# A change to a kernel

A Trainium2 kernel in Tile. Each change is traced through the code before it is run; then its result is given, and at the end why.

## The inputs

From the reference program:

~~~python
D_MODEL = 1024
BATCH = 1
SEQ = 2048
DEPTH = 1
DEC_BATCH = 1
DEC_SEQ = 32
PAST_LEN = 1024
CHUNK = 64
SB_HEADS = 8
SB_HEAD_DIM = 64
SB_WIDTH = SB_HEADS * SB_HEAD_DIM
SB_BLOCK = 128
RW_HEADS = 8
RW_HEAD_DIM = 64
RW_WIDTH = RW_HEADS * RW_HEAD_DIM
DECAY_LORA = 64
AAA_LORA = 64
GATE_LORA = 160
RW_SHIFT_WIDTH = 3 * RW_WIDTH + DECAY_LORA + AAA_LORA + GATE_LORA
PROJ_WIDTH = 3 * SB_WIDTH + RW_SHIFT_WIDTH
FFN_HIDDEN = -(-8 * D_MODEL // (3 * 256)) * 256
RMS_EPS = 1e-6
GN_EPS = 64e-5
DECAY_SCALE = math.exp(-0.5)
kernel_name = 'hybrid_stickbreak_rwkv7_stream_step'
_drawn_inputs = setup_inputs
def setup_inputs(seed: int = 0) -> dict:
    key = jax.random.key(seed)
    ks = jax.random.split(key, 26)
    nrm = lambda i, shape, scale: scale * jax.random.normal(ks[i], shape, jnp.float32)
    L = DEPTH
    return {
        'x_prompt': nrm(0, (BATCH, SEQ, D_MODEL), 1.0),
        'x_sample': nrm(1, (DEC_BATCH, DEC_SEQ, D_MODEL), 1.0),
        'cache_k': nrm(2, (L, DEC_BATCH, PAST_LEN, SB_HEADS, SB_HEAD_DIM), 1.0),
        'cache_v': nrm(3, (L, DEC_BATCH, PAST_LEN, SB_HEADS, SB_HEAD_DIM), 1.0),
        'state_wkv': nrm(4, (L, DEC_BATCH, RW_HEADS, RW_HEAD_DIM, RW_HEAD_DIM), 0.3),
        'state_shift': nrm(5, (L, DEC_BATCH, 1, RW_SHIFT_WIDTH), 1.0),
        'norm_mix_g': 1.0 + nrm(6, (L, D_MODEL), 0.02),
        'w_in': nrm(7, (L, D_MODEL, PROJ_WIDTH), D_MODEL ** -0.5),
        'mu_shift': jax.random.uniform(ks[8], (L, RW_SHIFT_WIDTH), jnp.float32),
        'w0': nrm(9, (L, RW_WIDTH), 0.5),
        'w_decay_up': nrm(10, (L, DECAY_LORA, RW_WIDTH), 0.1 * DECAY_LORA ** -0.5),
        'a0': nrm(11, (L, RW_WIDTH), 0.1),
        'w_aaa_up': nrm(12, (L, AAA_LORA, RW_WIDTH), 0.1 * AAA_LORA ** -0.5),
        'w_gate_up': nrm(13, (L, GATE_LORA, RW_WIDTH), GATE_LORA ** -0.5),
        'k_k': 0.85 + nrm(14, (L, RW_WIDTH), 0.02),
        'k_a': 1.0 + nrm(15, (L, RW_WIDTH), 0.02),
        'r_k': nrm(16, (L, RW_HEADS, RW_HEAD_DIM), 0.1),
        'ln_x_w': 1.0 + nrm(17, (L, RW_WIDTH), 0.02),
        'ln_x_b': nrm(18, (L, RW_WIDTH), 0.02),
        'w_out': nrm(19, (L, D_MODEL, D_MODEL), D_MODEL ** -0.5),
        'norm_ffn_g': 1.0 + nrm(20, (L, D_MODEL), 0.02),
        'w_gate': nrm(21, (L, D_MODEL, FFN_HIDDEN), D_MODEL ** -0.5),
        'w_up': nrm(22, (L, D_MODEL, FFN_HIDDEN), D_MODEL ** -0.5),
        'w_down': nrm(23, (L, FFN_HIDDEN, D_MODEL), FFN_HIDDEN ** -0.5),
        'norm_final_g': 1.0 + nrm(24, (D_MODEL,), 0.02),
    }
def setup_inputs(seed=0):
    import zlib
    import numpy as np
    out = dict(_drawn_inputs(seed))
    spreads = {}
    factors = {'w_decay_up': 5.176,
     'k_k': 64.0,
     'k_a': 2.72,
     'ln_x_w': 8.0,
     'ln_x_b': 8.0,
     'norm_ffn_g': 4.481,
     'norm_final_g': 8.138,
     'cache_k': 3.085}
    for name, (base, spread) in spreads.items():
        noise = np.random.default_rng([zlib.crc32(name.encode()), seed]).standard_normal(out[name].shape)
        drawn = base * np.exp(spread * noise) if base else spread * noise
        out[name] = jnp.asarray(drawn.astype(out[name].dtype))
    for name, factor in factors.items():
        out[name] = (out[name] * factor).astype(out[name].dtype)
    return out
~~~

## The kernel

This version passes the check below. Parts that the changes do not touch are left out, as marked.

~~~python
import math
from contextlib import ExitStack, contextmanager
import concourse.bass as bass
import concourse.tile as tile
from concourse import mybir
from concourse.masks import make_identity
from concourse._compat import with_exitstack
F32 = mybir.dt.float32
F32R = mybir.dt.float32r
AF = mybir.ActivationFunctionType
ALU = mybir.AluOpType
AX = mybir.AxisListType
PSUM = bass.MemoryType.PSUM
DRAM = bass.MemoryType.DRAM
P = 128
# ... lines 16 to 21 left out
H = 8
# ... lines 23 to 27 left out
CH = 64
NCH = TP // CH
MX = 768
# ... lines 31 to 42 left out
def kernel_body(ctx: ExitStack, tc: tile.TileContext, x_prompt, x_sample, cache_k, cache_v,
# ... lines 44 to 49 left out
    PE, ACT, DVE, POOL, SP = nc.tensor, nc.scalar, nc.vector, nc.gpsimd, nc.sync
# ... lines 51 to 72 left out
    const = ctx.enter_context(tc.tile_pool(name="const", bufs=1))
    ident = const.tile([P, P], F32, name="ident")
    make_identity(nc, ident)
    neghalf = const.tile([P, H], F32, name="neghalf")
    POOL.memset(neghalf, -0.5)
# ... lines 78 to 80 left out
    POOL.tensor_copy(identr, ident)
# ... lines 82 to 91 left out
        (eng or DVE).tensor_tensor(lo, src, f32(hi), ALU.subtract)
    def rms_rstd(pool, ss, n, scale):
        r = pool.tile([P, 1], F32, tag="rstd", name="rstd", bufs=6)
        POOL.tensor_scalar(ss[:n], ss[:n], scale, 1e-6, ALU.mult, ALU.add)
        POOL.tensor_tensor(r[:n], ss[:n], neghalf[:n, 0:1], ALU.pow)
        return r
    with tc.tile_pool(name="pa0", bufs=1) as pe, tc.tile_pool(name="pa1", bufs=1) as pa, \
            tc.tile_pool(name="pa2", bufs=2) as pb, tc.tile_pool(name="pa3", bufs=1, side="right") as pr, \
            tc.tile_pool(name="psA", bufs=5, space=PSUM) as psA, \
            tc.tile_pool(name="psT", bufs=3, space=PSUM) as psT:
        def r4(name):
            return pe.tile([P, D], F32, tag="r4", name=name, bufs=2)
        def x4(name):
            return pr.tile([P, D], F32, tag="x", name=name, bufs=4)
        gb = pe.tile([P, D], F32, name="gb")
        xready = {}
        def prep_x(sb, T0, ti, n):
            xt = x4("xt")
            SP.dma_start(xt[:n], xP[T0 + ti * P:T0 + ti * P + n, :] if n == P else xS)
            ss = pb.tile([P, 1], F32, tag="ss", name="ss", bufs=6)
            junk = pe.tile([P, D], mybir.dt.bfloat16, tag="junk", name="junk", bufs=1)
            ACT.activation(junk[:n], xt[:n], AF.Square, accum_out=ss[:n])
            xready[sb, ti] = (xt, rms_rstd(pb, ss, n, 1.0 / D), n)
        def norm_x(sb, ti):
            xt, rstd, n = xready[sb, ti]
            if rstd is not None:
                DVE.scalar_tensor_tensor(xt[:n], xt[:n], rstd[:n], gb[:n], ALU.mult, ALU.mult)
                xready[sb, ti] = (xt, None, n)
            return xt
        for ti in range(2):
            prep_x(0, 0, ti, P)
            if ti == 1:
                SP.dma_start(gb, norm_mix_g.to_broadcast([P, D]))
        rows = r4("prow")[:, 0:P]
        DVE.memset(rows, 0.0)
        R_MU, R_ST, R_W0, R_A0, R_KK, R_KA, R_RK, R_PV, R_VE = 0, 15, 30, 34, 38, 42, 46, 50, 64
        cols = pe.tile([P, P], F32, name="pcols")
        def load_rows():
            SP.dma_start(rows[R_MU:R_MU + 14, :], mu_shift[0, 0:1792].rearrange("(r p) -> r p", p=P))
            SP.dma_start(rows[R_MU + 14:R_MU + 15, 0:32], mu_shift[0:1, 1792:1824])
            SP.dma_start(rows[R_ST:R_ST + 14, :], state_shift[0, 0, 0, 0:1792].rearrange("(r p) -> r p", p=P))
            SP.dma_start(rows[R_ST + 14:R_ST + 15, 0:32], state_shift[0, 0, 0:1, 1792:1824])
            for r0, src in ((R_W0, w0[0]), (R_A0, a0[0]), (R_KK, k_k[0]), (R_KA, k_a[0]),
                            (R_RK, r_k[0].rearrange("h d -> (h d)"))):
                SP.dma_start(rows[r0:r0 + 4, :], src.rearrange("(r p) -> r p", p=P))
        def load_cols():
            pcol = psT.tile([P, 512], F32, tag="tr", name="pcol")
            PE.transpose(pcol[:, 0:P], rows, ident)
            DVE.tensor_copy(cols, pcol[:, 0:P])
        def col(r):
            return cols[:, r:r + 1]
        shp = pa.tile([P, 15], F32, name="shp")
        shs = pa.tile([P, 15], F32, name="shs")
        DVE.memset(shp, 0.0)
        DVE.memset(shs, 0.0)
        prevc = pa.tile([P, 15], F32, name="prevc")
        DVE.memset(prevc, 0.0)
        mneg = pe.tile([P, MX + 2], F32, tag="df", name="mneg")[:, 0:P]
        POOL.memset(mneg, NEG)
        POOL.affine_select(mneg, mneg, [[1, P]], ALU.is_ge, 0.0, base=0, channel_multiplier=-1)
        POOL.tensor_copy(mnegr, mneg)
        for j in range(4):
            POOL.tensor_copy(mnegs[32 * j:32 * j + 32, :], mneg[0:32, 0:32])
        m64 = pe.tile([P, MX], mybir.dt.bfloat16, name="m64")
        mA = pe.tile([P, P], F32, name="mA")
        POOL.memset(mA, 1.0)
        for r in (0, 64):
            POOL.affine_select(mA[r:r + 64, 0:64], mA[r:r + 64, 0:64], [[1, 64]], ALU.is_gt, 0.0,
                               base=0, channel_multiplier=-1)
            POOL.affine_select(mA[r:r + 64, 64:128], mA[r:r + 64, 64:128], [[1, 64]], ALU.is_ge, 0.0,
# ... lines 162 to 172 stand in the diff
        wdec = pe.tile([P, 512], F32R, name="wdec")
        waaa = pe.tile([P, 512], F32R, name="waaa")
        wlow = pe.tile([P, 512], F32R, name="wlow")
        def low_rank_weights():
            for wt, src, r in ((wdec, w_decay_up[0], 0), (waaa, w_aaa_up[0], 64)):
                raw = r4("rawl")
                SP.dma_start(raw[0:64, 0:512], src)
                SP.dma_start(raw[64:128, 0:512], src)
                ACT.copy(wt, raw[:, 0:512])
                DVE.tensor_tensor(wlow[r:r + 64], raw[r:r + 64, 0:512], f32(wt[r:r + 64]), ALU.subtract)
        order = [("dwda", 0, W3 + 1536, P), ("dg", 0, W3 + 1664, P), ("dg2", 0, W3 + 1792, 32)]
        for c in range(4):
            for nm, base in (("k", W3 + 512), ("r", W3), ("q", 0), ("v", W3 + 1024), ("ka", 512), ("va", 1024)):
                order.append((nm, c, base + c * P, P))
        NG = len(order)
        early = [x for x in order if x[0] in ("dwda", "dg", "dg2", "k", "r", "v")]
        tailq = [x for x in order if x[0] in ("q", "ka", "va")]
        lastq = early[:3]
        for c in range(4):
            lastq += early[3 + 3 * c:6 + 3 * c] + tailq[c:c + 1]
        lastq += tailq[4:]
        orders = [order, order, lastq]
        jobs = [(sb, g) for sb in range(3) for g in range(NG)]
        later = []
        loaded, raws = {}, {}
        def load_raw(i):
            if i >= len(jobs):
                return
            _, _, c0, wd = orders[jobs[i][0]][jobs[i][1]]
            raw = pb.tile([P, KT, P], F32, tag="wraw", name="wraw", bufs=2)
            (ACT if i else SP).dma_start(raw[:, :, 0:wd], win[:, c0:c0 + wd].rearrange("(k p) c -> p k c", p=P))
            raws[i] = raw
        def load_w(i):
            if i >= len(jobs):
                return
            wd = orders[jobs[i][0]][jobs[i][1]][3]
            raw = raws.pop(i)
            wh = pb.tile([P, KT, P], F32R, tag="wh", name="wh", bufs=3)
            wl = pb.tile([P, KT, P], F32R, tag="wl", name="wl", bufs=3)
            split(wh[:, :, 0:wd], wl[:, :, 0:wd], raw[:, :, 0:wd], DVE)
            loaded[i] = (wh, wl)
        def defer(n, fn):
            later.append([n, fn])
        def run_deferred(which=None):
            for e in list(later if which is None else which):
                e[0] -= 1
                if e[0] <= 0:
                    later.remove(e)
                    e[1]()
        def superblock(sb, T0, NTILE):
            NP = NTILE * P
            NT = NP + (TS if sb == 0 else 0)
            WT = NP + (CH if sb == 0 else 0)
            NC = WT // CH
            NCP = NP // CH
            tiles = [(i * P, P) for i in range(NTILE)] + ([(NP, TS)] if sb == 0 else [])
            slices = [(0, 256), (256, NT)] if sb != 1 else [(0, 384), (384, NT)]
            ch0 = T0 // CH
            hh = pa.tile([P, KT, MX], F32R, tag="hh", name=f"hh{sb}")
            hl = pa.tile([P, KT, MX], F32R, tag="hl", name=f"hl{sb}")
            todo = list(enumerate(tiles))
            ahead = [2, 3] if sb == 0 else []
            def need(cols_):
                while todo and todo[0][1][0] < cols_:
                    ti, (t0, n) = todo.pop(0)
                    if (sb, ti) not in xready:
                        prep_x(sb, T0, ti, n)
                    xt = norm_x(sb, ti)
                    xready.pop((sb, ti))
                    if ti + 4 < len(tiles):
                        ahead.append(ti + 4)
                    for q in range(2):
                        pt = psT.tile([P, 4, P], F32, tag="tr", name="pt")
                        for k in range(4):
                            kt = 4 * q + k
                            PE.transpose(pt[:, k, 0:n], xt[:n, kt * P:(kt + 1) * P], ident[:n, :n])
# ... lines 249 to 252 left out
                while ahead:
                    ti = ahead.pop(0)
                    if (sb, ti) not in xready and ti in [t[0] for t in todo]:
                        prep_x(sb, T0, ti, tiles[ti][1])
            def tok_major(dst, src, copy):
                for q0 in range(0, len(tiles), 4):
                    pt = psT.tile([P, 4, P], F32, tag="tr", name="ptok")
                    m = min(q0 + 4, NTILE) - q0
                    for ti in range(q0, min(q0 + 4, len(tiles))):
                        t0, n = tiles[ti]
                        PE.transpose(pt[0:n, ti - q0, :], src[:, t0:t0 + n], ident)
# ... lines 264 to 267 left out
            def colgroup(w, wd, evac):
                wh, wl = w
                for si, (s0, s1) in enumerate(slices):
                    need(s1)
                    if sb == 0 and si == 1 and not later:
                        load_cols()
                    ps = psA.tile([P, 512], F32, tag="mm", name="mm")
                    i = 0
                    for a_, b_ in ((wh, hh), (wl, hh), (wh, hl)):
                        for kt in range(KT):
                            PE.matmul(ps[0:wd, 0:s1 - s0], a_[:, kt, 0:wd], b_[:, kt, s0:s1],
                                      start=i == 0, stop=i == 3 * KT - 1)
                            i += 1
                    evac(ps, s0, s1)
            def shift_group(w, ri, wd, dst):
                xp = pe.tile([P, MX + 2], F32, tag="xp", name="xp", bufs=2)
                ACT.copy(xp[0:wd, 0:1], prevc[0:wd, ri:ri + 1])
                def evac(ps, s0, s1):
                    e = min(s1, NP)
                    ACT.copy(xp[0:wd, 1 + s0:1 + e], ps[0:wd, 0:e - s0])
                    if s1 > NP:
                        ACT.copy(xp[0:wd, NP + 2:NP + 2 + TS], ps[0:wd, NP - s0:s1 - s0])
# ... lines 290 to 293 left out
                df = pe.tile([P, MX + 2], F32, tag="df", name="df")
# ... lines 295 to 297 left out
                DVE.scalar_tensor_tensor(dst[0:wd, 0:NP], df[0:wd, 0:NP], mu, xp[0:wd, 1:NP + 1],
                                         ALU.mult, ALU.add)
                if sb == 0:
                    ACT.copy(shs[0:wd, ri:ri + 1], xp[0:wd, NP + 1 + TS:NP + 2 + TS])
                    DVE.scalar_tensor_tensor(dst[0:wd, NP:NT], df[0:wd, NP + 1:NP + 1 + TS], mu,
                                             xp[0:wd, NP + 2:NP + 2 + TS], ALU.mult, ALU.add)
            def c3(t):
                return t[:, 0:WT].rearrange("p (c t) -> p c t", t=CH)
# ... lines 306 to 311 left out
            thst = pe.tile([P, MX], F32R, tag="thst", name="thst")
            dast = pe.tile([P, MX], F32R, tag="dast", name="dast")
            sgt = pe.tile([P, 2, MX], F32R, tag="KB", name="sgt")
            sgh, sgl = sgt[:, 0], sgt[:, 1]
            sg2 = pe.tile([P, 2, MX], F32R, tag="QR", name="sg2")[0:96, 0]
            bon = pa.tile([P, 6, H], F32, tag="bon", name="bon", bufs=2)
            live = {}
            def g_dwda(w, c):
                dwda = pe.tile([P, MX], F32, tag="t_a", name="dwda")
                shift_group(w, 12, P, dwda)
                th = pe.tile([P, MX], F32, tag="t_b", name="th")
                ACT.activation(th[0:64, 0:NT], dwda[0:64, 0:NT], AF.Tanh)
                split(thst[0:64, 0:NT], thst[64:128, 0:NT], th[0:64, 0:NT])
                ACT.copy(dast[64:128, 0:NT], dwda[64:128, 0:NT])
                DVE.tensor_tensor(dast[0:64, 0:NT], dwda[64:128, 0:NT], f32(dast[64:128, 0:NT]), ALU.subtract)
                if sb == 0:
                    low_rank_weights()
            def g_dg(w, c):
                dg = pe.tile([P, MX], F32, tag="av", name="dg")
                shift_group(w, 13, P, dg)
                ACT.activation(dg[:, 0:NT], dg[:, 0:NT], AF.Sigmoid)
                split(sgh[:, 0:NT], sgl[:, 0:NT], dg[:, 0:NT])
            def g_dg2(w, c):
                dg2 = pe.tile([P, MX], F32, tag="kk", name="dg2")
                shift_group(w, 14, 32, dg2)
                ACT.activation(dg2[0:32, 0:NT], dg2[0:32, 0:NT], AF.Sigmoid)
                split(sg2[0:32, 0:NT], sg2[32:64, 0:NT], dg2[0:32, 0:NT])
                ACT.copy(sg2[64:96, 0:NT], f32(sg2[0:32, 0:NT]))
                wgt = pr.tile([P, 2, MX], F32R, tag="hl6", name="wgt", bufs=1).rearrange("p a b -> p (a b)")
                wg = [wgt[:, i * 512:(i + 1) * 512] for i in range(3)]
                raw = r4("rawg")
                SP.dma_start(raw[:, 0:512], w_gate_up[0, 0:P, :])
                for r in (0, 32, 64):
                    SP.dma_start(raw[r:r + 32, 512:1024], w_gate_up[0, P:160, :])
                split(wg[0], wg[1], raw[:, 0:512])
                ACT.copy(wg[2][0:96], raw[0:96, 512:1024])
                DVE.tensor_tensor(wg[2][64:96], raw[64:96, 512:1024], f32(wg[2][64:96]), ALU.subtract)
                def gate():
                    for ti, (t0, n) in enumerate(tiles):
                        ps = psA.tile([P, 512], F32, tag="mm", name="gps")
                        for i, (a_, b_) in enumerate(((sgh, wg[0]), (sgl, wg[0]), (sgh, wg[1]),
                                                      (sg2, wg[2][0:96]))):
                            PE.matmul(ps[0:n], a_[:, t0:t0 + n], b_, start=i == 0, stop=i == 3)
                        gg = x4("gg0")
                        ACT.copy(gg[0:n, 0:512], ps[0:n])
                        tk = T0 + t0 if n == P else TP
                        SP.dma_start(g_d[tk:tk + n], gg[0:n, 0:512])
                defer(2, gate)
            def g_k(w, c):
                cs0 = c * P
                kr = pe.tile([P, MX], F32, tag="kr", name="kr")
                live["kr"] = kr
                shift_group(w, 4 + c, P, kr)
                def stage1():
                    sg = pe.tile([P, MX], F32, tag="t_a", name="sg")
                    av = pe.tile([P, MX], F32, tag="av", name="av")
                    for (s0, s1) in slices:
                        both = [(psA.tile([P, 512], F32, tag="mm", name="lora"), *x) for x in
                                ((wdec, thst, sg, R_W0, 0), (waaa, dast, av, R_A0, 64))]
                        for ps, wt, st, dst, r0, r in both:
                            PE.matmul(ps[:, 0:s1 - s0], wt[:, cs0:cs0 + P], st[:, s0:s1], start=True, stop=False)
                        for ps, wt, st, dst, r0, r in both:
                            PE.matmul(ps[:, 0:s1 - s0], wlow[r:r + 64, cs0:cs0 + P], st[r:r + 64, s0:s1],
                                      start=False, stop=True)
                        for ps, wt, st, dst, r0, r in both:
                            ACT.activation(dst[:, s0:s1], ps[:, 0:s1 - s0], AF.Sigmoid, bias=col(r0 + c))
                    if sb == 0:
                        for t in (kr, sg, av):
                            POOL.memset(t[:, NT:WT], 0.0)
                    cs = pe.tile([P, MX], F32, tag="t_b", name="cs")
                    DVE.tensor_tensor_scan(cs[:, 0:WT], m64[:, 0:WT], sg[:, 0:WT], 0.0, ALU.mult, ALU.add)
                    tmp = pe.tile([P, MX], F32, tag="t_a", name="tmp")
                    ACT.activation(tmp[:, 0:WT], kr[:, 0:WT], AF.Square, scale=col(R_KK + c))
                    defer(1, lambda: stage2(av, cs, tmp))
                def stage2(av, cs, tmp):
                    E65 = pe.tile([P, 12, 65], F32, tag="E65", name="E65")
                    Em = pe.tile([P, MX], F32, tag="Em", name="Em")
                    POOL.memset(E65[:, :, 0:1], 1.0)
                    ACT.activation(E65[:, 0:NC, 1:65], c3(cs), AF.Exp, scale=-DS)
                    ACT.activation(Em[:, 0:WT], cs[:, 0:WT], AF.Exp, scale=DS)
                    for e in range(2):
# ... lines 393 to 412 stand in the diff
                    POOL.tensor_tensor(QR[:, 0:NC, 64:128], c3(rr), E65[:, 0:NC, 1:65], ALU.mult)
                    POOL.tensor_tensor(kk[:, 0:WT], kk[:, 0:WT], av[:, 0:WT], ALU.mult)
                    POOL.tensor_tensor(KB[:, 0:NC, 64:128], c3(kk), c3(Em), ALU.mult)
                    DVE.tensor_scalar(av[:, 0:WT], av[:, 0:WT], -1.0, col(R_KA + c), ALU.add, ALU.mult)
                    DVE.scalar_tensor_tensor(kr[:, 0:WT], av[:, 0:WT], 1.0, kr[:, 0:WT], ALU.add, ALU.mult)
                    POOL.tensor_tensor(KB[:, 0:NC, 0:64], c3(kr), c3(Em), ALU.mult)
                    DVE.scalar_tensor_tensor(rr[:, 0:WT], rr[:, 0:WT], col(R_RK + c), kr[:, 0:WT],
                                             ALU.mult, ALU.mult)
                    chunk_dst(lambda a, m: QR_d[a:a + m, c].rearrange("j p t -> p j t"), 0, NC,
                              lambda o, m: QR[:, o:o + m, :])
                    defer(3, lambda: scores(rr, KB, QR))
                def scores(rr, KB, QR):
                    psb = psT.tile([P, 512], F32, tag="tr", name="psb")
                    for ti, (t0, n) in enumerate(tiles):
                        PE.matmul(psb[0:n, 2 * ti:2 * ti + 2], rr[:, t0:t0 + n], bones2, start=True, stop=True)
                    ACT.copy(bon[:, 0:NTILE, 2 * c:2 * c + 2],
                                    psb[:, 0:2 * NTILE].rearrange("p (t h) -> p t h", h=2))
                    if sb == 0:
                        ACT.copy(bon[0:TS, NTILE, 2 * c:2 * c + 2], psb[0:TS, 2 * NTILE:2 * NTILE + 2])
                    for j0 in range(0, NC, 4):
                        nj = min(4, NC - j0)
                        pt = psT.tile([P, 4, P], F32, tag="tr", name="ptk")
                        for j in range(nj):
                            PE.transpose(pt[:, j, :], KB[:, j0 + j, :], ident)
                        kbt = pe.tile([P, 4, P], F32, tag="kbt", name="kbt", bufs=2)
                        ACT.copy(kbt[:, 0:nj, :], pt[:, 0:nj, :])
                        chunk_dst(lambda a, m: KBt_d[a:a + m, :, cs0:cs0 + P].rearrange("j p n -> p j n"), j0, nj,
                                  lambda o, m: kbt[:, o:o + m, :])
                        a4 = r4("a4").rearrange("p (j e t) -> p j e t", j=4, e=2)
                        pss = [psA.tile([P, 4, P], F32, tag="mm", name=f"a4ps{e}") for e in range(2)]
                        for j in range(nj):
                            for e, ps in enumerate(pss):
                                PE.matmul(ps[:, j, :], KB[64 * e:64 * e + 64, j0 + j, :],
                                          QR[64 * e:64 * e + 64, j0 + j, :], start=True, stop=True)
                        for e, ps in enumerate(pss):
                            DVE.tensor_tensor(a4[:, 0:nj, e, :], ps[:, 0:nj, :],
                                              mA.unsqueeze(1).to_broadcast([P, nj, P]), ALU.mult)
                        chunk_dst(lambda a, m: A4_d[a:a + m, :, 2 * c:2 * c + 2, :].rearrange("j p h t -> p j h t"),
                                  j0, nj, lambda o, m: a4[:, o:o + m])
                    if c % 2 == 1:
                        inverse(c)
                defer(1, stage1)
            def g_r(w, c):
                rr = pe.tile([P, MX], F32, tag="rr", name="rr")
                live["rr"] = rr
                shift_group(w, c, P, rr)
                if sb == 0:
                    POOL.memset(rr[:, NT:WT], 0.0)
            def inverse(c):
                hs = 2 * c - 2
                At = pr.tile([P, 32, 32], F32, tag="At", name="At")
                Ti = pr.tile([P, 32, 32], F32, tag="Ti", name="Ti")
                blocks = [(ch0, NCP, 0), (ch0, NCP, 1)] + ([(NCH, 1, 0)] if sb == 0 else [])
                n = 0
                for (jb, nj, d_) in blocks:
                    for h_ in range(4):
                        SP.dma_start(At[n + h_:n + 4 * nj:4], A4_d[jb:jb + nj, 64 + 32 * d_:96 + 32 * d_, hs + h_,
                                                                   32 * d_:32 * d_ + 32])
                    n += 4 * nj
                POOL.memset(Ti[0:n], 0.0)
                POOL.memset(Ti[0:n].rearrange("p a b -> p (a b)")[:, 0:1024:33], 1.0)
                def part(i0, i1):
                    for i in range(i0, i1):
                        m = 31 - i
                        t2 = pr.tile([P, 256], F32, tag="t2", name="t2")
                        tv = t2[0:n, 0:m * (i + 1)].rearrange("p (a b) -> p a b", b=i + 1)
                        DVE.tensor_tensor(tv, At[0:n, i, i + 1:32].unsqueeze(2).to_broadcast([n, m, i + 1]),
                                          Ti[0:n, i, 0:i + 1].unsqueeze(1).to_broadcast([n, m, i + 1]), ALU.mult)
                        DVE.tensor_tensor(Ti[0:n, i + 1:32, 0:i + 1], Ti[0:n, i + 1:32, 0:i + 1], tv, ALU.subtract)
                    if i1 == 31:
# ... lines 483 to 491 left out
                for k, (i0, i1) in enumerate((i, min(i + w_, 31)) for i in range(0, 31, w_)):
                    defer(k + 1, lambda i0=i0, i1=i1: part(i0, i1))
            def g_v(w, c):
                cs0 = c * P
                vx = pr.tile([P, MX], F32, tag="qf", name="vx", bufs=2)
# ... lines 497 to 505 left out
                defer(1, fin)
                if c == 3:
                    defer(4 if sb == 2 else 5, outputs)
                    if sb == 2:
                        defer(2, last_rows)
            def outputs():
                ln = x4("ln")
                SP.dma_start(ln[:, 0:512], ln_x_w.to_broadcast([P, 512]))
                SP.dma_start(ln[:, 512:1024], ln_x_b.to_broadcast([P, 512]))
                lnw, lnb = ln[:, 0:512], ln[:, 512:1024]
                def load(ti, t0, n):
# ... lines 517 to 520 left out
                    defer(1, lambda: work(t, ti, tk, n))
                def work(t, ti, tk, n):
                    gg, vv = t[0:n, 0:512], t[0:n, 512:1024]
                    v3 = vv.rearrange("p (h d) -> p h d", d=HD)
                    DVE.tensor_tensor(v3, v3, bon[0:n, ti, :].unsqueeze(2).to_broadcast([n, H, HD]), ALU.mult)
                    DVE.tensor_tensor(vv, vv, lnb[0:n], ALU.add)
                    POOL.tensor_tensor(vv, vv, gg, ALU.mult)
                    DVE.tensor_tensor(gg, gg, lnw[0:n], ALU.mult)
                    defer(1, lambda: store(t, tk, n))
# ... lines 530 to 532 left out
                for ti, (t0, n) in enumerate(tiles):
                    defer(ti + 1, lambda ti=ti, t0=t0, n=n: load(ti, t0, n))
            def g_qk(w, c, dst, keep):
                qf = pr.tile([P, MX], F32, tag="qf", name="qf", bufs=2)
                qhl = pr.tile([P, 2, MX], F32R, tag="hl6", name="qhl", bufs=1)
                qh, ql = qhl[:, 0], qhl[:, 1]
                def evac(ps, s0, s1):
                    ACT.copy(qf[:, s0:s1], ps[:, 0:s1 - s0])
                    ACT.copy(qh[:, s0:s1], ps[:, 0:s1 - s0])
                    DVE.tensor_tensor(ql[:, s0:s1], ps[:, 0:s1 - s0], f32(qh[:, s0:s1]), ALU.subtract)
# ... lines 543 to 551 left out
            def g_ka(w, c):
# ... lines 553 to 560 left out
                defer(1, fin)
            def g_va(w, c):
                vq = pr.tile([P, MX], F32, tag="qf", name="vq", bufs=2)
                def evac(ps, s0, s1):
                    ACT.copy(vq[:, s0:s1], ps[:, 0:s1 - s0])
                colgroup(w, P, evac)
                dv = pr.tile([P, 2, MX], F32, tag="hl6", name="dv", bufs=1)[:, 0]
# ... lines 568 to 576 left out
                def fin():
# ... lines 578 to 585 left out
                    for q0 in range(0, NTILE, 4):
                        pt = psT.tile([P, 4, P], F32, tag="tr", name="pdv")
                        m = min(q0 + 4, NTILE) - q0
                        for i in range(m):
                            PE.transpose(pt[:, i, :], dv[:, (q0 + i) * P:(q0 + i + 1) * P], ident)
                        vs = r4("vs").bitcast(F32R).rearrange("p (j h e) -> p j h e", j=4, h=2)
# ... lines 592 to 595 left out
                defer(1, fin)
# ... lines 597 to 610 left out
        def last_rows():
            for sh, dst in ((shp, prompt_shift), (shs, sample_shift)):
                pt = psT.tile([P, 512], F32, tag="tr", name="ptsh")
                PE.transpose(pt[0:15, 0:P], sh, ident)
# ... lines 615 to 654 left out
    def wo_rows(psum, w, ops, xt, n, dst):
        mh, ml = ops
        ps = psum.tile([P, 512], F32, tag="mo", name="mo")
        for j, (a_, b_) in enumerate(((mh, w[0]), (mh, w[1]), (ml, w[0]))):
            for kt in range(KT):
                PE.matmul(ps[0:n], a_[:, kt, 0:n], b_[:, kt, :], start=j + kt == 0, stop=j == 2 and kt == KT - 1)
            yield 1.7
        DVE.tensor_tensor(dst, ps[0:n], xt[:n], ALU.add)
    with tc.tile_pool(reuse_waits="tile", name="bp", bufs=6) as bp, \
            tc.tile_pool(reuse_waits="tile", name="bk", bufs=6) as bk, \
            tc.tile_pool(reuse_waits="tile", name="bq", bufs=3) as bq, \
            tc.tile_pool(reuse_waits="tile", name="br", bufs=2) as br, \
            tc.tile_pool(reuse_waits="tile", name="psZ", bufs=3, space=PSUM) as psZ, \
            tc.tile_pool(reuse_waits="tile", name="psW", bufs=2, space=PSUM) as psW, \
            tc.tile_pool(reuse_waits="tile", name="psO", bufs=1, space=PSUM) as psO, \
            tc.tile_pool(reuse_waits="tile", name="psR", bufs=1, space=PSUM) as psR, \
            tc.tile_pool(reuse_waits="tile", name="psX", bufs=1, space=PSUM) as psX:
        NB, LAG, LAG2, LOOK, RW = 12, 4, 2, 8, PAST + TS + 1
        def stick(z, R, n, before):
            ACT.activation(R[:, 0:n], z[:, 0:n], AF.Sigmoid, scale=-0.125)
            rv = R[:, 0:n][:, ::-1]
            DVE.tensor_tensor_scan(rv, rv, z[:, 0:n], before, ALU.mult, ALU.bypass)
        def s_stick(z, R, b, k0, n):
# ... lines 678 to 680 left out
            DVE.tensor_tensor_scan(rv, rv, rv, R[:, k0 + n:k0 + n + 1], ALU.mult, ALU.bypass)
            POOL.tensor_tensor(b[:, 0:n], b[:, 0:n], R[:, k0 + 1:k0 + n + 1], ALU.mult)
# ... lines 683 to 705 left out
        def scores(h, qg, kc, j):
# ... lines 707 to 710 left out
            PE.matmul(z[:, 0:n], state[h, qg][:, 0, js], k[:, 0:n], start=True, stop=False)
            PE.matmul(z[:, 0:n], state[h, qg][:, 1, js], k[:, 0:n], start=False, stop=kc != qg)
            if kc == qg:
                PE.matmul(z[:, n - P:n], identr, mnegr, start=False, stop=True)
# ... lines 715 to 717 left out
        def turn(h, qg, kc, kb):
            j0 = kb if kc == qg else 0
            pt = psW.tile([P, 512], F32, tag="wt", name="wt")
            for j in range(j0, 4):
                PE.transpose(pt[:, j * P:(j + 1) * P], state[h, qg, kc, j][:, kb * P:(kb + 1) * P], ident)
# ... lines 723 to 727 left out
        def values(h, qg, kc, kb):
# ... lines 729 to 731 left out
            if kc == qg and kb == 0:
                state[h, qg, "o"] = psO.tile([P, 512], F32, tag="av", name="av")
            av = state[h, qg, "o"]
            PE.matmul(av[:, c0:], v[:, kb, :], wh[:, c0:], start=kc == qg and kb == 0, stop=False)
            PE.matmul(av[:, c0:], v[:, kb, :], wl[:, c0:], start=False, stop=kc == 0 and kb == 3)
            if kc == 0 and kb == 3:
                ob = bq.tile([64, 512], F32, tag="ob", name="ob", bufs=1)
                oT = bq.tile([64, 512], F32, tag="oT", name="oT", bufs=2)
                for j in range(4):
                    ACT.activation(ob[:, j * P:(j + 1) * P], av[64:128, j * P:(j + 1) * P], AF.Identity,
                                   bias=state[h, "ve"][:, 4 * qg + j:4 * qg + j + 1])
                DVE.tensor_tensor(oT, av[0:64, :], ob, ALU.add)
                SP.dma_start(mixT_d[h * HD:(h + 1) * HD, qg * 512:(qg + 1) * 512], oT)
        def s_scores(kc, e):
# ... lines 746 to 750 left out
            elif e == 0:
# ... lines 752 to 754 left out
                for c in range(4):
                    pt = psW.tile([P, 512], F32, tag="wt", name="ckt")
                    for j in range(4):
                        PE.transpose(pt[:, j * P:(j + 1) * P], ck[:, j, c * P:(c + 1) * P], ident)
# ... lines 759 to 762 left out
            if kc == 2:
                PE.matmul(z[:, 0:n], ident, mnegs, start=True, stop=False)
            for c in range(4):
                rhs = kTs[64 * e:64 * e + 64, c, :] if kc == 2 else state["kT", kc][64 * e:64 * e + 64, c, :]
                PE.matmul(z[32 * c:32 * c + 32, 0:n], qTs[64 * e:64 * e + 64, c, :], rhs,
# ... lines 768 to 771 left out
        def s_turn(kc, e):
            n = TS if kc == 2 else 512
            pt = psW.tile([P, 512], F32, tag="wt", name="wts")
            for k0 in range(0, n, P):
                m = min(P, n)
                PE.transpose(pt[0:m, k0:k0 + P], state["b", kc, e][:, k0:k0 + m], ident)
# ... lines 778 to 781 left out
        def s_values(kc, e):
            n = TS if kc == 2 else 512
            if kc == 2 and e == 0:
                av = psO.tile([P, 512], F32, tag="av", name="avs")
                state["o"] = av
                PE.matmul(av[0:64, 0:H * TS], vTs[:, 0:HD], zr.to_broadcast([TS, H * TS]), start=True, stop=False)
            av, wT = state["o"], state["w", kc, e]
            for k0 in range(0, n, P):
                m = min(P, n)
                for c in range(4):
                    h = 2 * c + e
                    vv = vTs[:, h * HD:(h + 1) * HD] if kc == 2 else state["ck", kc][:, k0 // P, h * HD:(h + 1) * HD]
                    PE.matmul(av[0:64, h * TS:(h + 1) * TS], vv, wT[0:m, k0 + 32 * c:k0 + 32 * c + 32],
                              start=False, stop=kc == 0 and k0 == 384 and e == 1 and c == 3)
            if kc == 0 and e == 1:
                os_ = bq.tile([64, 512], F32, tag="oT", name="os", bufs=2)
                ACT.copy(os_[:, 0:256], av[0:64, 0:256])
# ... lines 799 to 844 left out
        def normalise(Yt, t0, n):
# ... lines 846 to 850 left out
            st = br.tile([P, 2, H], F32, tag="lnst", name="lnst")
            DVE.tensor_reduce(st[0:n, 0], y3, AX.X, ALU.add)
            DVE.scalar_tensor_tensor(y3, st[0:n, 0].unsqueeze(2).to_broadcast([n, H, HD]), -1.0 / HD, y3,
                                     ALU.mult, ALU.add)
# ... lines 855 to 857 left out
            DVE.tensor_reduce(st[0:n, 1], sq[0:n].rearrange("p (h d) -> p h d", d=HD), AX.X, ALU.add)
            POOL.tensor_scalar(st[0:n, 1], st[0:n, 1], 1.0 / HD, 64e-5, ALU.mult, ALU.add)
            POOL.tensor_tensor(st[0:n, 1], st[0:n, 1], neghalf[0:n], ALU.pow)
            yield
            DVE.tensor_tensor(y3, y3, st[0:n, 1].unsqueeze(2).to_broadcast([n, H, HD]), ALU.mult)
            eng = DVE if t0 == TP - P else POOL
            eng.tensor_tensor(Yt[0:n], Yt[0:n], gl[0:n], ALU.mult)
            eng.tensor_tensor(Yt[0:n], Yt[0:n], ge[0:n], ALU.add)
# ... lines 866 to 868 left out
            for c in range(4):
                PE.transpose(pt[:, c, 0:n], Yt[0:n, c * P:(c + 1) * P], ident[0:n, 0:n])
# ... lines 871 to 875 left out
        def recurrence():
            up_ = slice(64, 128)
            def final_state(S, dst):
                pt = psR.tile([P, 512], F32, tag="rw", name="sft")
                for h in range(H):
                    PE.transpose(pt[0:64, h * 64:(h + 1) * 64], S[up_, h * 64:(h + 1) * 64], ident[up_, up_])
# ... lines 882 to 911 left out
            def merge1(c):
# ... lines 913 to 917 left out
                for h in range(H):
                    PE.matmul(mp[96:128, h * 32:(h + 1) * 32], AB[64:96, h, 32:64], T1[64:96, h, :],
# ... lines 920 to 922 left out
            def merge2(c):
# ... lines 924 to 927 left out
                for h in range(H):
                    PE.matmul(xp_[64:96, h * 32:(h + 1) * 32], M[96:128, h, :], TTt[96:128, h, 32:64],
# ... lines 930 to 938 left out
            sv_ = br.tile([64, H, 64], F32, tag="Us", name="s0")
            SP.dma_start(sv_, state_wkv[0, 0].rearrange("h v n -> v h n"))
            pt = psR.tile([P, 512], F32, tag="rw", name="s0t")
            for h in range(H):
                PE.transpose(pt[0:64, h * 64:(h + 1) * 64], sv_[:, h, :], ident[0:64, 0:64])
# ... lines 944 to 951 left out
            for ci, ch in enumerate(seq):
# ... lines 953 to 956 left out
                for h, hs in heads:
                    PE.matmul(up[up_, hs], QA[:, h, 0:64], VST[:, hs], start=True, stop=True)
# ... lines 959 to 966 left out
                for h, hs in heads:
                    PE.matmul(sp_[up_, hs], TTt[up_, h, :], Us[up_, hs], start=True, stop=True)
# ... lines 969 to 975 left out
                for h, hs in heads:
                    PE.matmul(np_[up_, hs], KBt[:, hs], VS[:, hs], start=True, stop=True)
# ... lines 978 to 981 left out
                DVE.tensor_tensor(Sn[up_], np_[up_], VST[up_], ALU.add)
                s3 = Sn[up_].rearrange("p (h v) -> p h v", h=H)
                DVE.tensor_tensor(s3, s3, PC[up_, ch, :].unsqueeze(2).to_broadcast([64, H, 64]), ALU.mult)
# ... lines 985 to 988 left out
                for h, hs in heads:
                    PE.matmul(yp[e:e + 64, hs], QA[:, h, 64:128], VST[:, hs], start=h == 0, stop=False)
                for h, hs in heads:
                    PE.matmul(yp[e:e + 64, hs], AB[up_, h, 64:128], VS[up_, hs], start=False, stop=h == H - 1)
# ... lines 993 to 1042 left out
    with tc.tile_pool(reuse_waits="tile", name="c1", bufs=1) as cp, tc.tile_pool(reuse_waits="tile", name="psM", bufs=6, space=PSUM) as psM, \
            tc.tile_pool(reuse_waits="tile", name="psC", bufs=2, space=PSUM) as psT:
# ... lines 1045 to 1051 left out
        def to_columns(nm, o, m, src):
            pt = psT.tile([P, 4, P], F32, tag="tr", name="pt")
            for k in range(4):
                PE.transpose(pt[:, k, 0:m], src[:, k * P:(k + 1) * P], ident[:m, :m])
# ... lines 1056 to 1077 left out
        with tc.tile_pool(reuse_waits="tile", name="co", bufs=2) as co:
            gb = co.tile([P, D], F32, name="gb", bufs=1)
            SP.dma_start(gb, norm_ffn_g.to_broadcast([P, D]))
# ... lines 1081 to 1088 left out
            for at, (t0, n, i, dhs) in enumerate(tiles):
# ... lines 1090 to 1101 left out
                if i is not None:
                    xt = row2("h2")
                    rstd = row_stats(x1s[0, i][:n], n, xt)
                    DVE.scalar_tensor_tensor(xt[:n], x1s[0, i][:n], rstd[:n], gb[:n], ALU.mult, ALU.mult)
# ... lines 1106 to 1109 left out
        with tc.tile_pool(reuse_waits="tile", name="cw", bufs=5, side="right") as cw, \
                tc.tile_pool(reuse_waits="tile", name="cf", bufs=2) as cf:
# ... lines 1112 to 1122 left out
            def prepare(g, c):
# ... lines 1124 to 1127 left out
                for r, t in ((ra, t0 + o), (rb, t0 + half + o)):
                    SP.dma_start(r[:m], x1_d[t:t + m])
                    rstd = row_stats(r[:m], m, rc)
                    DVE.scalar_tensor_tensor(r[:m], r[:m], rstd[:m], gains["g"][:m], ALU.mult, ALU.mult)
# ... lines 1132 to 1148 left out
            def weights(j):
# ... lines 1150 to 1160 left out
                s1 = s("s1", a21, a22, ALU.add)
                yield halves(a11, DVE)
                s2 = s("s2", s1, a11, ALU.subtract)
                yield halves(s2, DVE)
                yield halves(s1, POOL)
                yield halves(s("s3", a11, a21, ALU.subtract), POOL)
                yield halves(a12, POOL)
                yield halves(s("s4", a12, s2, ALU.subtract), POOL)
                yield halves(a22, POOL)
            def hidden(g, j):
# ... lines 1171 to 1173 left out
                def product(nm):
                    ps = psM.tile([P, 512], F32, tag="mo", name="p" + nm)[:, 0:n]
                    (wh, wl), (bh, bl) = next(left), bops[nm]
                    i = 0
                    for a_, b_ in ((wh, bh), (wl, bh), (wh, bl)):
                        for k in range(4):
                            PE.matmul(ps, a_[:, k, :], b_[:, k, 0:n], start=i == 0, stop=i == 11)
                            i += 1
                    return ps
                def halve(cs, gate, up):
                    ACT.activation(gate, gate, AF.Silu)
                    DVE.tensor_tensor(up, up, gate, ALU.mult)
# ... lines 1186 to 1188 left out
                DVE.tensor_tensor(u2, product("t2"), q1, ALU.add)
                yield
                p5 = product("t1")
                DVE.tensor_tensor(u4, p5, u2, ALU.add)
                yield
                DVE.tensor_tensor(u3, product("t3"), u2, ALU.add)
                DVE.tensor_tensor(u2, p5, u3, ALU.add)
                yield
                c11 = product("b21")
                DVE.tensor_tensor(c11, c11, q1, ALU.add)
# ... lines 1199 to 1206 left out
                DVE.tensor_tensor(c12, c12, u4, ALU.add)
                halve(slice(n, 2 * n), u2, c12)
                yield
                DVE.tensor_tensor(u3, product("t4"), u3, ALU.add)
                halve(slice(0, n), u3, c11)
            def down(g, js):
                last = js[-1] == NJ - 1
                for i, (t0, n) in enumerate(row_tiles(g)):
                    x1 = x1s[g, i]
                    for dh in range(2):
                        ds_ = slice(dh * 512, dh * 512 + 512)
                        ps = psM.tile([P, 512], F32, tag="mo", name="dn")
                        k = 0
                        for j in js:
                            hh, hl, wh, wl = hid[g, j]
                            for a_, b_ in ((hh, wh), (hl, wh), (hh, wl)):
                                PE.matmul(ps[0:n], a_[:, i * P:i * P + n], b_[:, ds_],
                                          start=k == 0, stop=k == 3 * len(js) - 1)
                                k += 1
                        DVE.tensor_tensor(x1[:n, ds_], x1[:n, ds_], ps[0:n], ALU.add)
                    if last:
                        yt = row2("yt")
                        rstd = row_stats(x1[:n], n, yt)
                        DVE.scalar_tensor_tensor(yt[:n], x1[:n], rstd[:n], gains["g"][:n], ALU.mult, ALU.mult)
# ... lines 1231 to 1239 left out
            gain(norm_ffn_g.to_broadcast([P, D]))
            for g in range(len(groups)):
                more = g + 1 < len(groups)
                for j in range(NJ):
# ... lines 1244 to 1254 left out
                    if more and j == 1 and g:
                        gain(norm_ffn_g.to_broadcast([P, D]))
                    if more and j in (4, 8, 12):
                        prepare(g + 1, j // 4 - 1)
                    if more and j == 15:
                        gain(norm_final_g.unsqueeze(0).to_broadcast([P, D]))
# ... lines 1261 to 1285 left out
~~~

## The check

Each version is built for the chip and then run in the instruction-level simulator with its race detector on. The run must end, and the outputs must be finite and agree with the reference within bounds. A version can fail by a data race, a semaphore race, a deadlock, NaN or inf, wrong values, a read of memory that it has not written, or a refusal by the build. The simulator fills memory that was never written with NaN and refuses most reads of bytes that still belong to an earlier tile. Tile gives a tile its slot at its first write; tiles of one tag take their slots in the order in which the code first writes them, while other ready work may be reordered; a deadlock over slots is found when the kernel is built. The race detector takes semaphore waits and drains, with what follows from them, as order. Queue order serves between TensorE's matmuls and transposes, except in the row-tile case below; on another engine it does not order a compute instruction's write after an earlier compute instruction's read, whatever the distance. It also counts as data races, when nothing orders them, two engines on one PSUM bank and 32-partition quadrant, reads included; two matmuls from different row tiles of one tiling mode into one bank and quadrant; and two Pool instructions in which different Q7 cores both read or both write the same 16 partitions, the cores being counted from each operand's start partition. A wait on an engine's compute instruction covers its earlier compute instructions. Most reads of SBUF or PSUM bytes last written under another tensor's name are refused, padding included.

## Change 1, to the kernel above

~~~diff
--- before.py
+++ after.py
@@ -162,11 +162,18 @@
                                base=0, channel_multiplier=-1)
         DVE.memset(m64, 1.0)
         DVE.memset(m64.rearrange("p (c t) -> p c t", t=CH)[:, :, 0:1], 0.0)
-        bones = pe.tile([P, P], F32, name="bones")
-        DVE.memset(bones, 0.0)
-        DVE.memset(bones[0:64, 0:64], 1.0)
-        DVE.memset(bones[64:128, 64:128], 1.0)
-        bones2 = pe.tile([P, 2], F32, name="bones2")
+        selh = pe.tile([12, P], F32, name="selh")
+        POOL.memset(selh, 1.0)
+        bones2 = pe.tile([P, 8], F32, name="bones2")
+        bones2, selt = bones2[:, 0:2], bones2[0:12, 2:8]
+        sel = r4("sel")[0:12]
+        blk, odd = sel[:, 0:12].rearrange("r (t e) -> r t e", e=2), sel[:, 16:18]
+        POOL.memset(blk, 1.0)
+        POOL.affine_select(blk, blk, [[-2, 6], [-1, 2]], ALU.is_equal, 0.0, base=0, channel_multiplier=1)
+        DVE.tensor_reduce(selt, blk, AX.X, ALU.add)
+        DVE.tensor_reduce(odd, blk.rearrange("r t e -> r e t"), AX.X, ALU.add)
+        s2 = selh.rearrange("r (e c) -> r e c", e=2)
+        DVE.tensor_tensor(s2, s2, odd.unsqueeze(2).to_broadcast([12, 2, 64]), ALU.mult)
         DVE.memset(bones2, 0.0)
         DVE.memset(bones2[0:64, 0:1], 1.0)
         DVE.memset(bones2[64:128, 1:2], 1.0)
@@ -393,20 +400,33 @@
                         POOL.tensor_copy(PC[64:128, ch0:ch0 + NCP, 2 * c + e], E65[64 * e:64 * e + 64, 0:NCP, 64])
                         if sb == 0:
                             POOL.tensor_copy(PC[64:128, NCH:NCH + 1, 2 * c + e], E65[64 * e:64 * e + 64, NCP:NC, 64])
-                    nrm = pe.tile([P, MX], F32, tag="t_b", name="nrm")
+                    nt = (WT + P - 1) // P
+                    ps = psT.tile([P, 512], F32, tag="tr", name="nps")
+                    st = pe.tile([P, MX], F32, tag="t_b", name="st")[:, 0:12]
+                    if WT % P:
+                        POOL.memset(st, 1.0)
+                    for ti in range(nt):
+                        n = min(P, WT - ti * P)
+                        PE.matmul(ps[0:n, 2 * ti:2 * ti + 2], tmp[:, ti * P:ti * P + n], bones2, start=True, stop=True)
+                    DVE.tensor_scalar_max(st[:, 0:2 * (WT // P)], ps[:, 0:2 * (WT // P)], 1e-24)
+                    if WT % P:
+                        DVE.tensor_scalar_max(st[0:WT % P, 2 * nt - 2:2 * nt], ps[0:WT % P, 2 * nt - 2:2 * nt], 1e-24)
+                    POOL.tensor_tensor(st, st, neghalf[:, 0:1].to_broadcast([P, 12]), ALU.pow)
+                    defer(1, lambda: stage3(av, E65, Em, st))
+                def stage3(av, E65, Em, st):
+                    rr = live["rr"]
+                    kk = pe.tile([P, MX], F32, tag="kk", name="kk")
+                    pn = psT.tile([P, 512], F32, tag="tr", name="pn")
+                    PE.transpose(pn[0:12, 0:P], st, ident)
+                    rn = pe.tile([P, MX], F32, tag="t_b", name="rn")[0:12]
+                    DVE.tensor_tensor(rn.rearrange("r (t n) -> r t n", n=P), pn[0:12, 0:P].unsqueeze(1).to_broadcast([12, 6, P]),
+                                      selt.unsqueeze(2).to_broadcast([12, 6, P]), ALU.mult)
                     for s0 in range(0, WT, 512):
                         s1 = min(s0 + 512, WT)
-                        ps = psA.tile([P, 512], F32, tag="mm", name="nps")
-                        PE.matmul(ps[:, 0:s1 - s0], bones, tmp[:, s0:s1], start=True, stop=True)
-                        ACT.activation(nrm[:, s0:s1], ps[:, 0:s1 - s0], AF.Sqrt)
-                    POOL.tensor_scalar_max(nrm[:, 0:WT], nrm[:, 0:WT], 1e-12)
-                    DVE.reciprocal(nrm[:, 0:WT], nrm[:, 0:WT])
-                    defer(1, lambda: stage3(av, E65, Em, nrm))
-                def stage3(av, E65, Em, nrm):
-                    rr = live["rr"]
-                    kk = pe.tile([P, MX], F32, tag="kk", name="kk")
-                    DVE.scalar_tensor_tensor(kk[:, 0:WT], kr[:, 0:WT], col(R_KK + c), nrm[:, 0:WT],
-                                             ALU.mult, ALU.mult)
+                        ps = psA.tile([P, 512], F32, tag="mm", name="nbc")
+                        PE.matmul(ps[:, 0:s1 - s0], selh, rn[:, s0:s1], start=True, stop=True)
+                        DVE.scalar_tensor_tensor(kk[:, s0:s1], kr[:, s0:s1], col(R_KK + c), ps[:, 0:s1 - s0],
+                                                 ALU.mult, ALU.mult)
                     KB = pe.tile([P, 12, P], F32, tag="KB", name="KB")
                     QR = pe.tile([P, 12, P], F32, tag="QR", name="QR")
                     POOL.tensor_tensor(QR[:, 0:NC, 0:64], c3(kk), E65[:, 0:NC, 0:64], ALU.mult)
~~~

### Trace

1. The diff in order.
 - Setup: `bones` goes. New are `selh` [12,128], `bones2` as a [128,8] tile with views `bones2` (columns 0:2) and `selt` (rows 0:12, columns 2:8), and `sel`, a tile on tag "r4" with views `blk` and `odd`.
 - stage2: `nrm`, its Sqrt, max and reciprocal go. New are `nps` on psT tag "tr", `st` (12 columns of a "t_b" tile), per-tile matmuls of width 2, maxima and a POOL `pow`.
 - stage3: a transpose of `st` into `pn` (psT), `rn` on "t_b", and `nbc` matmuls on psA read by the DVE product that writes `kk`.

2. Does the selection pattern hold? `affine_select` keeps 1.0 where p - 2t - e equals 0. Row 0 keeps (t=0,e=0), row 5 keeps (2,1), row 11 keeps (5,1). `selt` sums over e, so selt[r,t] is 1 where r//2 = t. `odd` sums over t, so odd[r,e] is 1 where r%2 = e. `s2` then makes selh[r, 64e+c] equal to odd[r,e]. The values are as intended.

3. Does `DVE.memset(bones2, 0.0)` erase `selt`? The line `bones2, selt = bones2[:, 0:2], bones2[0:12, 2:8]` rebinds the name first, so the memset covers columns 0:2 only. `selt` keeps its sums.

4. Does `sel` upset tag "r4" (bufs=2)? First writes come in the order `prow`, `sel`, `rawl`. `sel` takes the second slot. The last reader of `prow` is the transpose in `load_cols`, issued inside the first `colgroup` at si = 1. `low_rank_weights()` runs after `shift_group` in `g_dwda`, so that reader precedes it. `sel` is released after its readers, which are setup work. No cycle appears.

5. Superblock sizes. MX is 768, and `c3` and E65 allow 12 chunks. With SEQ 2048 there are 16 row tiles over three superblocks. Superblock 0 carries 64 extra columns, so NTILE there is at most 5 (NP 640, NT 672, WT 704). Six tiles would give 832. The calls of `superblock` are in the left-out lines 615 to 654. The split `(0, 256), (256, NT)` for sb 0 and 2 against `(0, 384), (384, NT)` for sb 1 fits 5, 6, 5. The alternatives 5, 5, 6 and 4, 6, 6 are arithmetically possible; the last is the only one without a five-tile superblock whose WT is a multiple of 128.

6. stage2 for sb 0 with WT = 704: nt = 6 and WT % P = 64. `POOL.memset(st, 1.0)` writes all 12 columns. The matmuls write ps rows 0:128 at columns 0:10, and for ti = 5 rows 0:64 at columns 10:12 from tmp columns 640:704. `tmp` was written over 0:WT. The first maximum writes st[:, 0:10], the second st[0:64, 10:12]. Rows 64:128 of columns 10:12 hold 1.0. Unwritten PSUM rows are not read. Each `start=True` clears only bits of the bank, and every width-2 group is complete in one matmul, so no sum is lost, which agrees with the Trainium skill's PSUM page.

7. stage2 for sb 1 with WT = 768: nt = 6 and WT % P = 0. The memset is skipped, and the first maximum writes st[:, 0:12] whole. All columns are covered.

8. stage2 for sb 2 with WT = 640: nt = 5 and WT % P = 0. The memset is skipped. The matmuls run ti = 0 to 4, writing ps columns 0:10. `DVE.tensor_scalar_max(st[:, 0:2 * (WT // P)], ...)` writes st[:, 0:10]. The second maximum is skipped. Who writes st[:, 10:12]? Nothing printed does. The next line, `POOL.tensor_tensor(st, st, neghalf[:, 0:1].to_broadcast([P, 12]), ALU.pow)`, reads all 12 columns on 128 partitions.

9. What lies there? `st` is a fresh tile on tag "t_b" of pool pe with one slot. The slot's previous tile is `cs`, whose scan wrote columns 0:WT, bytes 40 to 47 of each partition among them. Those bytes were last written under `cs`, so the `pow` reads another tile's data, which is refused. The suspicion does not close.

10. The rest of stage2 and stage3, briefly. The power -0.5 of max(sum, 1e-24) equals 1 over max(norm, 1e-12), so the mathematics matches the removed Sqrt, max and reciprocal. The added POOL lines touch only `st` and `neghalf`, both in SBUF. The DVE products take one PSUM input each, as the Trainium skill's PSUM page demands. `rn` fills [12, 6*128] in full. The `nbc` matmul contracts 12 rows of `selh` and `rn`, and for column tile t only rows 2t and 2t+1 are non-zero, giving each 64-partition half its head's factor. The widths are at most 512, one bank.

11. Does the "t_b" chain `cs`, `st`, `rn` deadlock? `cs` is last read by the two Exp activations, issued before `st`. `st` is last read by the transpose into `pn`, issued before the first write of `rn`. `rn` is last read by the `nbc` matmuls, issued in the same stage3. The next `cs` comes with a later stage1. Each wait points backwards.

12. Weighing. The setup, sb 0 and sb 1 close under the likely sizes. The access that fails is the `pow` over st[:, 10:12] in a five-tile superblock without the 64-column tail, and it happens on every schedule. Only a 4, 6, 6 split in the unseen lines would avoid it, and the slice boundaries speak against that. The forecast is a refused read of bytes that this tile never wrote.

Verdict before the run: it reads memory that it has not written, or goes out of bounds (chance of passing: 10 in 100).

### Result

The version read memory that it had not written, or went out of bounds.

~~~text
RuntimeError: Attempt to read data for sbuf tensor st_6893 (id: 805) accessed memory that's potentially conflicting with
  - cs_6793 (line 388, id: 790)
~~~

## Trying a fix

Steps 8 and 9 found it: `st_6893` (id 805) is the `st` whose `pow` reads columns 10:12, and `cs_6793` (line 388, id 790) is the scan result that last wrote those "t_b" bytes, likely in superblock 2. Every `WT` below `MX` needs the fill.

~~~diff
--- before.py
+++ after.py
@@ -404,5 +404,5 @@
                     ps = psT.tile([P, 512], F32, tag="tr", name="nps")
                     st = pe.tile([P, MX], F32, tag="t_b", name="st")[:, 0:12]
-                    if WT % P:
+                    if WT < MX:
                         POOL.memset(st, 1.0)
                     for ti in range(nt):
~~~

With WT 640 the memset writes all 12 columns before the maxima replace 0:10, so `pow` and the transpose read only this tile's bytes. The spare columns hold 1.0, finite under the zeros of `selt`. WT 704 keeps its memset, and 768 is covered by the maximum. No tile or slot is added. The remaining risk is a later fault in stage3 that the refused read hid. Chance of passing: 88 in 100.

The patched version passed the check.

The run confirms that filling `st` whenever `WT` is below `MX` ends the refused read, and that no later fault was hidden in stage3; it was not run on a chip. The patch cures the fault and keeps the whole change. In the short superblock it adds one `POOL.memset` to each stage2, which the first maximum must follow. That this superblock is number 2 is a guess at left-out lines, which neither the message nor the second run settles.

## Why change 1 failed

The rule comes from the message and the check's text: most reads of bytes last written under another tensor's name are refused. A tile that takes over a slot must therefore write every byte that such a read, here the `pow`, covers, whether or not the value matters later. Before the change, `nrm` was written over `0:WT` by the Sqrt activations and read over `0:WT` only, so its reads shrank with the superblock.

On a chip (not run) harm is unlikely: the rows of `pn` from columns 10:12 are multiplied by `selt`, which is nonzero for them only in token tile 5, and `nbc` uses `rn` only up to WT = 640. The message names `cs` as the last writer, and columns 10:12 of `cs` hold running sums of `AF.Sigmoid` results. The stale values should therefore be positive and finite, and their powers would be multiplied by zero. Only a stale zero, which these sums should not hold, would give inf, and inf times zero is NaN.

The trace in hindsight. The forecast was right, and by the right cause; steps 8 and 9 decided it. Step 4 is not fully supported where it places the last reader of `prow` in the first `colgroup`: `load_cols` runs at si = 1 of every `colgroup` of superblock 0 that finds `later` empty, and not all lines that could fill `later` are printed. Step 5 rested on left-out lines for the 5, 6, 5 split, inferred from the slices; the result confirms that some superblock leaves columns of `st` unwritten, though the message does not print its WT. The patched version, which differs only in the memset's condition, settles the doubts closed in steps 2 to 4, 10 and 11 for the simulator.

To carry over. When a tile is read over a fixed width but written over a width that varies, check that the condition guarding its initial fill covers every width short of the one read, and not only a ragged last tile; a read narrowed to what was written would also keep the rule.
